# A change to a kernel

A Trainium2 kernel in Tile. Each change is traced through the code before it is run; then its result is given, and at the end why.

## The inputs

From the reference program:

~~~python
D_MODEL = 1024
BATCH = 1
SEQ = 1024
DEPTH = 1
MLA_HEADS = 8
MLA_Q_LORA = 256
MLA_KV_LORA = 128
MLA_NOPE_DIM = 64
MLA_ROPE_DIM = 32
MLA_V_DIM = 64
ROPE_THETA = 10000.0
Q_BLOCK = 128
SC_DIM = 256
SC_WIDTH = 3
SSD_HEADS = 4
SSD_HEAD_DIM = 64
SSD_GROUPS = 2
SSD_STATE = 128
SSD_CONV_WIDTH = 4
SSD_CHUNK = 128
FFN_DIM = 2816
FFN_CONV_WIDTH = 3
NORM_EPS = 1e-6
MLA_QK_DIM = MLA_NOPE_DIM + MLA_ROPE_DIM
MLA_OUT = MLA_HEADS * MLA_V_DIM
SSD_DIM = SSD_HEADS * SSD_HEAD_DIM
SSD_CONV_DIM = SSD_DIM + 2 * SSD_GROUPS * SSD_STATE
SSD_IN = SSD_DIM + SSD_CONV_DIM + SSD_HEADS
IN_WIDTHS = (MLA_Q_LORA, MLA_KV_LORA, MLA_ROPE_DIM, SC_DIM, SC_DIM, SC_DIM, SSD_IN)
IN_SPLITS = tuple(int(v) for v in np.cumsum(IN_WIDTHS)[:-1])
D_IN = sum(IN_WIDTHS)
D_MIX = MLA_OUT + SC_DIM + SSD_DIM
N_HEADS_A = 4
HEAD_DIM_A = 64
W_A = N_HEADS_A * 2 * HEAD_DIM_A
N_HEADS_B = 4
HEAD_DIM_B = D_MODEL // 8
W_B = N_HEADS_B * HEAD_DIM_B
CONV_W = 4
MLSTM_CHUNK = 64
EPS = 1e-6
def setup_inputs(seed=0):
    out = dict(first_inputs(seed))
    for name, value in second_inputs(seed + 1).items():
        if name != "x":
            out[name + "_2"] = value
    return out
def setup_inputs(seed=0):
    import zlib
    import numpy as np
    out = dict(_drawn_inputs(seed))
    spreads = {}
    factors = {'norm_ffn_pre': 2.82,
     'norm_ffn_post': 11.037,
     'mla_q_norm': 8.0,
     'mla_kv_norm': 8.0,
     'ssd_conv_b': 7.781,
     'ssd_dt_bias': 22.368,
     'ssd_norm': 30.112,
     'norm_a_2': 111.666,
     'norm_b_2': 96.828,
     'ssd_a_log': 8.0,
     'ffn_conv_b': 4.972,
     'norm_post_2': 13.955}
    for name, (base, spread) in spreads.items():
        noise = np.random.default_rng([zlib.crc32(name.encode()), seed]).standard_normal(out[name].shape)
        drawn = base * np.exp(spread * noise) if base else spread * noise
        out[name] = __import__('jax').numpy.asarray(drawn.astype(out[name].dtype))
    for name, factor in factors.items():
        out[name] = (out[name] * factor).astype(out[name].dtype)
    return out
~~~

## The kernel

This version passes the check below. Parts that the changes do not touch are left out, as marked.

~~~python
import itertools
import math
from contextlib import ExitStack
import numpy as np
import concourse.bass as bass
import concourse.tile as tile
from concourse import mybir
from concourse.masks import make_identity
from concourse._compat import with_exitstack
F32 = mybir.dt.float32
F32R = mybir.dt.float32r
BF16 = mybir.dt.bfloat16
I32 = mybir.dt.int32
# ... lines 14 to 16 left out
PSUM = bass.MemoryType.PSUM
P = 128
S = 1024
D = 1024
NT = 8
EPS = 1e-6
NEG = -1e30
MLA_SCALE = 96.0 ** -0.5
INV_FREQ = [float(v) for v in (1.0 / np.power(np.float64(10000.0), np.arange(0, 32, 2) / 32.0)).astype(np.float32)]
@with_exitstack
def tile_two_blocks(ctx: ExitStack, tc: tile.TileContext, A: dict, out: bass.AP):
    nc = tc.nc
    x_in = A["x"][0]
    out2 = out[0]
    cp = ctx.enter_context(tc.tile_pool(name="const", bufs=1))
    sm = ctx.enter_context(tc.tile_pool(name="small", bufs=6))
    wp = ctx.enter_context(tc.tile_pool(name="wts", bufs=6))
    ap = ctx.enter_context(tc.tile_pool(name="arena", bufs=33))
    dp = ctx.enter_context(tc.tile_pool(name="dram", bufs=1, space=bass.MemoryType.DRAM))
    uid = [0]
    def nm(s):
        uid[0] += 1
        return f"{s}_{uid[0]}"
    def act_tile(shape, s="t", dt=F32):
        return ap.tile(shape, dt, tag="a", name=nm(s))
    def ex_tile(shape, s="ex"):
        return ap.tile(shape, F32, tag="ex", name=nm(s), bufs=4)
    def pt_tile(shape, s="pT", dt=F32):
        return ap.tile(shape, dt, tag="pT", name=nm(s), bufs=5)
    def ss_tile(shape, s="ss"):
        return ap.tile(shape, F32, tag="ssw", name=nm(s), bufs=2)
    def small(n, s="s"):
        return sm.tile([P, n], F32, tag=f"s{n}", name=nm(s))
    def mm(o, l, r, start, stop):
        nc.tensor.matmul(o, l, r, start=start, stop=stop)
# ... lines 52 to 58 left out
    identb = cp.tile([P, P], BF16, name="identb")
# ... lines 60 to 62 left out
    def tri(name, dt, fill_base, step_x, step_y, op, fill):
        t = cp.tile([P, P], dt, name=name)
        nc.gpsimd.memset(t, fill_base)
        nc.gpsimd.affine_select(out=t, in_=t, pattern=[[step_y, P]], compare_op=op, fill=fill, base=0,
                                channel_multiplier=step_x)
        return t
    cmask = tri("cmask", BF16, 0.0, 1, -1, ALU.is_ge, NEG)
# ... lines 70 to 86 left out
        return wp.tile(shape, dt, tag="hl", name=nm(s))
    def raw_tile(shape):
        return wp.tile(shape, F32, tag="raw", name=nm("raw"), bufs=2)
# ... lines 90 to 92 left out
    def wunit(srcs, kt, n, arena=False):
        mk = act_tile if arena else hl_tile
        raw = raw_tile([P, kt, n])
# ... lines 96 to 103 left out
    class HT:
        def __init__(self):
            self.t = {}
        def put(self, hf, j):
            if (hf, j) not in self.t:
                self.t[hf, j] = (act_tile([P, 2, 512], "hh", F32R), act_tile([P, 2, 512], "hl", F32R))
# ... lines 110 to 114 left out
    def norm_stages(get, gain, H, mk=None, on_pool=0):
        st = {}
        def n1(t):
            xt = get(t)
            xn = (mk or ex_tile)([P, D], "xn")
            ss = small(1)
            nc.scalar.activation(out=xn, in_=xt, func=AF.Square, accum_out=ss)
# ... lines 122 to 128 stand in the diff
                nc.vector.scalar_tensor_tensor(out=xn, in0=xt, scalar=r, in1=gain, op0=ALU.mult, op1=ALU.mult)
        def n3(t):
            hf, o = t // 4, (t % 4) * P
            xn = st.pop(t)[1]
            if callable(H):
                return H(t, xn)
            for q in range(2):
# ... lines 136 to 138 left out
                for j in range(2):
                    hi, lo = H.put(hf, 2 * q + j)
                    nc.scalar.copy(hi[:, :, o:o + P], pt[:, 2 * j:2 * j + 2, :])
                    nc.vector.tensor_tensor(out=lo[:, :, o:o + P], in0=pt[:, 2 * j:2 * j + 2, :],
                                            in1=hi[:, :, o:o + P].bitcast(F32), op=ALU.subtract)
        return n1, n2, n3
    def p_tr(shape=None):
        return ps.tile(shape or [P, 512], F32, tag="tp", name=nm("tp"), bufs=2)
    hooks = []
    def halfway():
        if hooks:
            hooks.pop()()
    def fm_mm(pt, w, H, kt):
        hi, lo = w
        for hf in range(2):
# ... lines 154 to 160 left out
    def tm_mm(o, units, H, t, some=range(8)):
        hf, c = t // 4, (t % 4) * P
        ks = []
# ... lines 164 to 172 left out
    class Pairs:
# ... lines 174 to 186 left out
                r = act_tile([P, 8, P], "raw")
# ... lines 188 to 219 left out
        def pieces(self, pt):
# ... lines 221 to 238 left out
            add = lambda o, x: nc.vector.tensor_tensor(out=o, in0=pt, in1=x, op=ALU.add)
# ... lines 240 to 250 left out
            else:
                add(f(1, 0), f(1, 0))
                add(f(7, 1), f(7, 1))
                t_ = u.pop((p, 1))
# ... lines 255 to 260 left out
        def result(self, p, which):
            return self.u.pop((p, (3, 7)[which]))
        def run(self, ps, done, also={}):
            due = []
            while self.done < len(self.seq):
                p, n = self.step(ps.tile([P, 512], F32, tag="m", name=nm("m")))
                if due:
                    due.pop(0)()
# ... lines 269 to 274 left out
    def tm_weights(w, cols, kc, arena=False):
        units = []
        n = sum(c1 - c0 for c0, c1 in cols)
        k = 0
        while k < 8:
            kk = min(kc, 8 - k)
            units.append(wunit([w[k * P:(k + kk) * P, c0:c1] for c0, c1 in cols], kk, n, arena))
            k += kk
        return units
# ... lines 284 to 298 stand in the diff
        nc.vector.tensor_scalar(out=nb, in0=mx[:, 0:1], scalar1=mx[:, 1:2] if n > 512 else -scale, scalar2=-scale if n > 512 else None,
                                op0=ALU.max if n > 512 else ALU.mult, **({"op1": ALU.mult} if n > 512 else {}))
        st[key] = (pts, nb)
    def soft_exp(st, key, ex, scale):
        pts, nb = st[key]
        sums = small(2, "sum")
        for i, (pt, b, w) in enumerate(pts):
            nc.scalar.activation(out=ex[:, b:b + w], in_=pt[:, 0:w], func=AF.Exp, scale=scale, bias=nb, accum_out=sums[:, i:i + 1])
        st[key] = (ex, sums, len(pts))
    def soft_rs(st, key):
        ex, sums, m = st[key]
# ... lines 310 to 314 left out
    c1 = ExitStack()
    cp1 = c1.enter_context(tc.tile_pool(name="const1", bufs=1))
    feat = cp.tile([P, 14 * 8 + 4 * 44], F32, name="feat")
    with tc.tile_pool(name="psA", bufs=3, space=PSUM) as ps:
# ... lines 319 to 368 left out
        ang, rn, tt, c_tm, s_tm, ns_tm = [trig[:, i] for i in range(6)]
# ... lines 370 to 384 left out
        def a_nm(t):
# ... lines 386 to 389 left out
            ct, st, nst = c_tm[:, t, :], s_tm[:, t, :], ns_tm[:, t, :]
# ... lines 391 to 398 left out
        def a_tr(t):
# ... lines 400 to 410 left out
            c0 = t * P
# ... lines 412 to 414 left out
        def rotary():
# ... lines 416 to 426 left out
            nc.vector.tensor_scalar(out=rn, in0=rn, scalar1=12582912.0, scalar2=None, op0=ALU.subtract)
# ... lines 428 to 437 left out
            nc.scalar.activation(out=tt, in_=ang, func=AF.Abs)
            nc.vector.tensor_scalar(out=tt, in0=tt, scalar1=-1.0, scalar2=math.pi / 2, op0=ALU.mult, op1=ALU.add)
            nc.scalar.activation(out=c_tm, in_=tt, func=AF.Sin)
        def rotary_q():
            cst = ss_tile([P, 8, P], "cst")
            nc.vector.memset(cst[:, :, 0:64], 0.0)
            nc.vector.tensor_copy(cst[:, :, 64:80], c_tm)
# ... lines 445 to 450 stand in the diff
            nc.vector.tensor_copy(CS[64:128, :], pt[64:128, :])
        def params():
            rows = tmp_tile([8, 8, P], "rows")
            rows2 = tmp_tile([8, 6, P], "rows2")
            rows3 = tmp_tile([44, 4, P], "rows3")
            nc.gpsimd.memset(rows, 0.0)
            nc.gpsimd.memset(rows2, 0.0)
            dq = nc.sync
            dq.dma_start(out=rows[:8, 0:4, :], in_=A["conv_qk_2"][0].rearrange("w (m p) -> m w p", p=P))
            dq.dma_start(out=rows[:6, 4:8, :], in_=A["ssd_conv_w"][0].rearrange("w (m p) -> m w p", p=P))
            dq.dma_start(out=rows2[:6, 0:1, :], in_=A["ssd_conv_b"].rearrange("w (m p) -> m w p", p=P))
            dq.dma_start(out=rows2[:2, 1:4, :], in_=A["sc_conv_w"][0].rearrange("w (m p) -> m w p", p=P))
            dq.dma_start(out=rows2[:4, 4:5, :], in_=A["norm_a_2"].rearrange("w (m p) -> m w p", p=P))
            dq.dma_start(out=rows2[:4, 5:6, :], in_=A["norm_b_2"].rearrange("w (m p) -> m w p", p=P))
            dq.dma_start(out=rows3[:44, 0:3, :], in_=A["ffn_conv_w"][0].rearrange("w (m p) -> m w p", p=P))
            dq.dma_start(out=rows3[:44, 3:4, :], in_=A["ffn_conv_b"].rearrange("w (m p) -> m w p", p=P))
            pt = ps.tile([P, 1024], F32, tag="p2", name="featp")
            spec = [(rows, i) for i in range(8)] + [(rows2, i) for i in range(6)]
            for i, (r, j) in enumerate(spec):
                nc.tensor.transpose(out=pt[:, i * 8:i * 8 + 8], in_=r[:, j, :], identity=ident[:8, :8])
            nc.vector.tensor_copy(feat[:, 0:112], pt[:, 0:112])
            pt = p_tr()
            for j in range(4):
# ... lines 474 to 481 stand in the diff
        zs = [act_tile([P, 4, 256], "zs") for _ in range(2)]
        def z_mm(t):
            pt = ps.tile([P, 1024], F32, tag="p2", name=nm("pz"))
            tm_mm(pt[:, :256], uz, H1, t)
            nc.scalar.activation(out=zs[t // 4][:, t % 4, :], in_=pt[:, :256], func=AF.Silu)
        def skip0(f):
            return lambda t: f(t) if t else None
        def ahead(t):
            if t + 4 < NT:
# ... lines 491 to 509 stand in the diff
            mix[j] = [act_tile([P, 2, 512], "mix") for _ in range(2)]
        mix_alloc(2)
        mix_alloc(3)
        ahead_w = {}
        def prefetch(c0):
            ahead_w[c0] = wunit([w_in[:, c0:c0 + P]], 8, P)
        def fm_unit(w, c0, H):
            u = ahead_w.pop(c0)
# ... lines 518 to 520 left out
        def conv_taps(acc, src, wf, width, m):
            for d in range(1, width):
                nc.vector.scalar_tensor_tensor(out=acc[:, d:S], in0=src[:, 0:S - d], scalar=wf(width - 1 - d, m),
                                               in1=acc[:, d:S], op0=ALU.mult, op1=ALU.add)
        xbc = [None] * 6
        ss_tag = ["tp", 2]
        def p_ss():
            return ps.tile([P, 512], F32, tag=ss_tag[0], name=nm("ss"), bufs=ss_tag[1])
# ... lines 529 to 603 left out
        def s_d(i):
# ... lines 605 to 617 left out
            for e in range(2):
# ... lines 619 to 622 left out
                st = pc[:, 3 * P + e * 64:3 * P + (e + 1) * 64]
# ... lines 624 to 701 left out
        V, qk, ktl = [], {}, []
        def project_v(j):
            V.append(act_tile([P, 2, 512], "V"))
            for i, o in enumerate(p_halves()):
                t = 2 * j + i
                th, tl = ckT[0][:, t * P:(t + 1) * P], ckT[1][:, t * P:(t + 1) * P]
                mm(o, th, kvh[:, 1, :], True, False)
                mm(o, th, kvl[:, 1, :], False, False)
                mm(o, tl, kvh[:, 1, :], False, True)
                nc.scalar.copy(V[j][:, i, :], o)
        def project_k(pr):
            if pr < 2:
                ktl.append([act_tile([P, S], "k") for _ in range(2)])
                for k2 in ktl[pr]:
                    nc.scalar.copy(k2[64:96, :], CS[32:64, :])
                    nc.vector.tensor_copy(k2[96:128, :], CS[32:64, :])
            k2 = ktl[pr % 2]
            qk[pr] = ([], k2)
            wh, wl = kvh[:, 0, pr * P:(pr + 1) * P], kvl[:, 0, pr * P:(pr + 1) * P]
            for hf, o in enumerate(p_halves()):
                c = slice(hf * 512, (hf + 1) * 512)
                mm(o, wh, ckT[0][:, c], True, False)
                mm(o, wh, ckT[1][:, c], False, False)
                mm(o, wl, ckT[0][:, c], False, True)
                nc.scalar.copy(k2[0][0:64, c], o[0:64])
                nc.vector.tensor_copy(k2[1][0:64, c], o[64:128])
        def project_q(pr, e):
            q2 = act_tile([P, S], "q")
            h = 2 * pr + e
            hi, lo = uq[h // 4]
            for hf, o in enumerate(p_halves()):
                c = slice(hf * 512, (hf + 1) * 512)
                for k in range(2):
                    wh, wl = hi[:, k, h % 4, :], lo[:, k, h % 4, :]
                    rh, rl = cqT[hf][0][:, k, :], cqT[hf][1][:, k, :]
                    mm(o, wh, rh, k == 0, False)
                    mm(o, wh, rl, False, False)
                    mm(o, wl, rh, False, k == 1)
                nc.scalar.copy(q2[0:64, c], o[0:64])
                nc.vector.tensor_tensor(out=q2[64:128, c], in0=o[64:128], in1=CS[64:128, c], op=ALU.mult)
            qk[pr][0].append(q2)
# ... lines 743 to 748 left out
        for q in range(ns):
            fast = q < NQ
            t0 = 2 * q if fast else 2 * NQ + 4 * (q - NQ)
            st = 1 if fast else 2
            t1 = t0 + st
            t2 = t0 + 2 * st
# ... lines 755 to 761 left out
            if q >= 8:
                for j, f in enumerate((s_e, s_f, s_g)):
                    at_turn(t2 + 1 + j, 0, f, q - 8)
        cols = [1440 + m * P for m in (0, 2, 4, 1, 3, 5)] + [c0 + i * P for i in range(2) for c0 in (672, 928, 416)]
        prefetch(cols[0])
        prefetch(cols[1])
        for n_, m in enumerate((0, 2, 4)):
            prefetch(cols[n_ + 2])
            xbc_unit(m)
# ... lines 771 to 778 stand in the diff
            if n_ == 6:
                kvh, kvl = load_kv()
            turn(2 * n_, 0)
            turn(2 * n_, 1)
            hooks.append(lambda: (turn(2 * n_ + 1, 0), turn(2 * n_ + 1, 1)))
# ... lines 784 to 787 left out
    with ExitStack() as ph:
        ps = ph.enter_context(tc.tile_pool(name="psB", bufs=2, space=PSUM, reuse_waits="tile"))
        def p_tp():
            return ps.tile([P, 512], F32, tag="tp", name=nm("tp"), bufs=2)
        def p_av():
            return ps.tile([P, 512], F32, tag="av", name=nm("av"), bufs=1)
        order = [7, 0, 6, 1, 5, 2, 4, 3]
        asteps = [(pr, qt) for pr in range(4) for qt in order]
        at = {}
# ... lines 797 to 803 stand in the diff
            n = (asteps[i][1] + 1) * P
            for e in range(2):
                ex, rs = soft_rs(at, (i, e))
                nc.gpsimd.tensor_scalar(out=ex[:, :n], in0=ex[:, :n], scalar1=rs, scalar2=1.0, op0=ALU.mult, op1=ALU.mult)
        def a_tp(i, e):
            pr, qt = asteps[i]
            ex = at.pop((i, e))[0]
            tl = []
            for b in range(0, qt + 1, 4):
                w = min(4, qt + 1 - b)
# ... lines 814 to 816 left out
                pT = pt_tile([P, 4, P])
                eng = nc.scalar.copy if e == 0 else nc.vector.tensor_copy
                eng(pT[:, 0:w, :], tp[:, :w * P].rearrange("p (a b) -> p a b", b=P))
                tl.append(pT)
            at[i, e, "T"] = tl
        def a_av(i):
            pr, qt = asteps[i]
            pav = p_av()
            for k in range(qt + 1):
# ... lines 826 to 829 left out
        def a_out(i):
            pr, qt = asteps[i]
# ... lines 832 to 865 left out
    with ExitStack() as ph:
        ps = ph.enter_context(tc.tile_pool(name="psC", bufs=3, space=PSUM, reuse_waits="tile"))
# ... lines 868 to 871 left out
        def out_proj(mixed, uo, gain, src, dst, extra, order, late=()):
            st = {}
# ... lines 874 to 922 left out
        def to_blocks(t, xn):
            c = slice((t % 4) * P, (t % 4 + 1) * P)
            pts = []
# ... lines 926 to 948 left out
        def blocks(c):
            f = lambda key, j: [x.bitcast(F32)[:, :, c] for x in HB[key, j]]
            tt = lambda eng, o, x, y, op: eng.tensor_tensor(out=o, in0=x, in1=y, op=op)
# ... lines 952 to 972 left out
    with ExitStack() as ph:
        ps = ph.enter_context(tc.tile_pool(name="psU", bufs=8, space=PSUM, reuse_waits="tile"))
# ... lines 975 to 991 left out
    with ExitStack() as ph:
        ps = ph.enter_context(tc.tile_pool(name="psF", bufs=6, space=PSUM, reuse_waits="tile"))
        KH = 11
        groups = [(2 * i, min(2, KH - 2 * i)) for i in range(6)]
        gq = {}
        def load_g(key, i):
            hf, kh = divmod(key, 2)
            k0, n = groups[i]
            t_ = pt_tile([P, 1, 512], "g") if n == 1 else act_tile([P, 2, 512], "g") if key != 3 else (ex_tile if i < 4 else ss_tile)([P, 2, 512], "g")
# ... lines 1001 to 1003 left out
        def w_block(q, kh, n, i):
            k0, m = groups[i]
            t_ = (raw_tile if q in (2, 3) else lambda shape: act_tile(shape, "raw"))([P, m, 512])
# ... lines 1007 to 1009 left out
        def tt(eng, o, x, y, op=ALU.add):
            eng.tensor_tensor(out=o, in0=x, in1=y, op=op)
# ... lines 1012 to 1020 left out
        def operands(q, i):
# ... lines 1022 to 1025 left out
            else:
# ... lines 1027 to 1029 left out
                elif q == 6:
                    tt(nc.gpsimd, l, l, gq[A11, i], SUB)
                elif q == 3:
                    tt(nc.gpsimd, l, l, gq[A21, i], SUB)
            b11, b12, b21, b22 = [wb.pop((q, i, kh, c), None) for kh in range(2) for c in range(2)]
            if q == 7:
                tt(nc.vector, b22, b22, b12, SUB)
            elif q in (4, 5, 6):
                tt(nc.gpsimd if q == 4 else nc.vector, b12, b12, b11, SUB)
                if q != 5:
                    tt(nc.vector if q == 4 else nc.gpsimd, b22, b22, b12, SUB)
                if q == 4:
                    tt(nc.gpsimd, b21, b21, b22, SUB)
            r = {1: b11, 2: b21, 3: b22, 4: b21, 5: b12, 6: b22, 7: b22}[q]
            parts = []
            for x, mk in ((l, lambda: act_tile([P, n, 512], "g", F32R)), (r, lambda: hl_tile([P, n, 512]))):
                hi, lo = mk(), mk()
                nc.scalar.copy(hi, x)
                tt(nc.vector, lo, x, hi.bitcast(F32), SUB)
                parts += [hi, lo]
            return parts
        yq = {}
        def y_tiles(q):
# ... lines 1053 to 1074 stand in the diff
            nc.sync.dma_start(out=xt, in_=x1d[t * P:(t + 1) * P, :])
            o = ex_tile([P, D], "xo")
            ss = small(2)
            for n in range(2):
# ... lines 1079 to 1081 left out
        def f_2(t, g1):
            xt, o, r, ys = fin[t]
            for n in range(2):
                c = slice(n * 512, (n + 1) * 512)
# ... lines 1086 to 1094 left out
        def finish(s_, t0, every):
            for lag, f in FIN[::-1]:
                t, r = divmod(s_ - lag, every)
                if r == 0 and 0 <= t < 4:
                    f(t0 + t)
# ... lines 1100 to 1105 stand in the diff
            ready[x] = operands(*x)
        for n_, (q, i) in enumerate(dorder):
            if n_ + LOAD < len(dorder):
                loads(*dorder[n_ + LOAD])
            if n_ + 2 < len(dorder):
# ... lines 1111 to 1128 stand in the diff
                    def n1d(t):
# ... lines 1130 to 1137 stand in the diff
    oad, yad = [[dp.tile([P, S], F32, name=f"{n}{h}") for h in range(4)] for n in ("oad", "yad")]
    vd, od = [[dp.tile([S, 256], F32, name=f"{n}{pr}") for pr in range(2)] for n in ("vd", "od")]
    qkd = [dp.tile([P, 4, S], F32, name=f"qkd{pr}") for pr in range(2)]
    zbd = [dp.tile([P, 2, S], F32, name=f"zbd{pr}") for pr in range(2)]
    gd2 = {n: [dp.tile([P, S], F32, name=f"{n}{d}") for d in range(8)] for n in ("ga", "gb")}
    c2 = ExitStack()
    cp2 = c2.enter_context(tc.tile_pool(name="const2", bufs=1, reuse_waits="tile"))
    with ExitStack() as ph:
        ps = ph.enter_context(tc.tile_pool(name="psD", bufs=2, space=PSUM, reuse_waits="tile"))
        def p_tp():
            return ps.tile([P, 512], F32, tag="tp", name=nm("tp"), bufs=2)
        def p_pj():
            return ps.tile([P, 512], F32, tag="pj", name=nm("pj"), bufs=pj_bufs[0])
        pj_bufs = [1]
        sc_bufs[0] = 5
        def unit_half(o, w, hf, ks=range(8)):
            hi, lo = w
            for k in ks:
# ... lines 1156 to 1164 stand in the diff
                        if k == 7:
                            sink(hf, o)
                        yield
            return lambda: wunit([w2[:, c0:c0 + P]], 8, P), run
        def tm_job(c0, sink):
            def run(u):
                for t in range(NT):
                    o = p_sc()
                    for k in range(0, 8, 2):
                        tm_mm(o[:, 0:256], u, H3, t, (k, k + 1))
                        if k == 6:
                            sink(t, o)
                        yield
            return lambda: tm_weights(w2, [(c0, c0 + 256)], 4), run
        def jobs(js):
            nxt = js[0][0]()
            for i, (_, run) in enumerate(js):
                cur = nxt
                if i + 1 < len(js):
                    nxt = js[i + 1][0]()
                yield from run(cur)
        p_tp()
        bc2 = ss_tile([P, 1024], "bc2")
        bcast(A["lambda_qk_2"].rearrange("o a b -> o (a b)"), 256, bc2[:, 0:256])
        bcast(A["b_if_2"], 8, bc2[:, 256:264])
# ... lines 1190 to 1195 left out
        nc.vector.tensor_tensor(out=lam[:, 2:3], in0=lam[:, 1:2], in1=lam[:, 0:1], op=ALU.subtract)
        nc.vector.tensor_scalar(out=lam[:, 2:3], in0=lam[:, 2:3], scalar1=-LAM0, scalar2=None, op0=ALU.add)
        nlam = lam[:, 2:3]
        na8 = cp2.tile([P, 4], F32, name="na8")
# ... lines 1200 to 1219 stand in the diff
        m2T = lf
        C = cp2.tile([P, 2, 129], F32, name="ml_C")
        Cf = C.rearrange("p a b -> p (a b)")
        gA, gB, u1, u2 = t32("ml_gA", P, 32), Cf[0:32, 0:P], Cf[:, P:P + 32], Cf[:, P + 32:P + 64]
        ends, rowE, rowM, mcol, mb, nsel = t32("ml_ends", 2, 32), t32("ml_rowE", 64, 1), t32("ml_rowM", 72, 1), t32("ml_mcol", 1, 32), t32("ml_mb", 68), t32("ml_nsel", 32, 32)
        M2 = []
        def ml_gates():
# ... lines 1227 to 1229 left out
            nc.scalar.activation(out=lf, in_=lf, func=AF.Exp, scale=-1.0)
            yield
            log1p(lf, u1, u2, w_)
            nc.vector.scalar_tensor_tensor(out=v8(lf), in0=fg, scalar=0.0, in1=v8(lf), op0=ALU.min, op1=ALU.subtract)
# ... lines 1234 to 1237 left out
            nc.vector.tensor_tensor(out=v8(w_), in0=ig, in1=v8(bT), op=ALU.subtract)
# ... lines 1239 to 1266 left out
            M2.append(b_)
# ... lines 1268 to 1277 left out
            nc.vector.tensor_tensor(out=win, in0=mbc, in1=m2T, op=ALU.subtract)
            nc.vector.tensor_tensor(out=enm, in0=bT, in1=m2T, op=ALU.add)
            nc.vector.tensor_tensor(out=wk, in0=w_, in1=mlb, op=ALU.subtract)
            nc.vector.tensor_tensor(out=dec, in0=mbc, in1=mlb, op=ALU.subtract)
            nc.scalar.activation(out=win, in_=win, func=AF.Exp)
            nc.scalar.activation(out=enm, in_=enm, func=AF.Exp, scale=-1.0)
            nc.scalar.activation(out=wk, in_=wk, func=AF.Exp)
# ... lines 1285 to 1305 stand in the diff
                nc.scalar.copy(v, o[:, 0:256])
                nc.sync.dma_start(out=dst[t * P:(t + 1) * P, :], in_=v)
            return f
        gts = cp2.tile([P, 8, 8], F32, name="gts")
        VA = {}
        def project_va(j, t):
            n = 264 if j == 0 else 256
            if t // 2 not in VA:
                VA[t // 2] = act_tile([P, 2, 512], "va")
            pt = p_sc()
            tm_mm(pt[:, :n], uv[j], H3, t)
            nc.scalar.copy(VA[t // 2][:, t % 2, j * 256:(j + 1) * 256], pt[:, 0:256])
# ... lines 1318 to 1345 stand in the diff
            n = (dsteps[i][1] + 1) * P
            e0, r0 = soft_rs(dt_, (i, 0))
            nc.gpsimd.tensor_scalar(out=e0[:, :n], in0=e0[:, :n], scalar1=r0, scalar2=1.0, op0=ALU.mult, op1=ALU.mult)
            e1, r1 = soft_rs(dt_, (i, 1))
            nc.vector.tensor_tensor(out=r1, in0=r1, in1=nlam, op=ALU.mult)
            nc.vector.scalar_tensor_tensor(out=e0[:, :n], in0=e1[:, :n], scalar=r1, in1=e0[:, :n], op0=ALU.mult, op1=ALU.add)
            dt_[i, "p"] = e0
        def d_tp(i):
            qt = dsteps[i][1]
            pp = dt_.pop((i, "p"))
            tl = []
            for b in range(0, qt + 1, 4):
                w = min(4, qt + 1 - b)
# ... lines 1359 to 1361 left out
                pT = pt_tile([P, 4, P])
                nc.scalar.copy(pT[:, 0:w, :], tp[:, :w * P].rearrange("p (a b) -> p a b", b=P))
                tl.append(pT)
            dt_[i, "T"] = tl
        def d_av(i):
            h, qt = dsteps[i]
            tl = dt_.pop((i, "T"))
            pav = p_pj()
            for k in range(qt + 1):
                mm(pav[:, 0:P], tl[k // 4][:, k % 4, :], VA[k // 2][:, k % 2, h * P:(h + 1) * P], k == 0, k == qt)
            dt_[i, "o"] = pav
        def d_sq(i):
            pav = dt_[i, "o"]
            on = sm.tile([P, P], F32, tag="on", name=nm("on"), bufs=2)
            ss = small(1)
            nc.scalar.activation(out=on, in_=pav[:, 0:P], func=AF.Square, accum_out=ss)
            dt_[i, "o"] = (pav, on, rstd_of(ss, 1, 1.0 / P))
        def d_on(i):
            pav, on, r = dt_[i, "o"]
            nc.vector.tensor_scalar(out=on, in0=pav[:, 0:P], scalar1=r, scalar2=None, op0=ALU.mult)
            dt_[i, "o"] = on
        def d_out(i):
            h, qt = dsteps[i]
            tp = p_tp()
            nc.tensor.transpose(out=tp[:, 0:P], in_=dt_.pop((i, "o")), identity=ident)
            nc.vector.tensor_scalar(out=oaT[h][:, qt * P:(qt + 1) * P], in0=tp[:, 0:P], scalar1=na8[:, h:h + 1], scalar2=None, op0=ALU.mult)
        nd = len(dsteps)
# ... lines 1389 to 1397 stand in the diff
        def parts(key, j):
            return [x.bitcast(F32) for x in (H3.t[1, j] if key == "12" else B[key, j])]
        def block_of(key, j, x):
            hi, lo = B[key, j] = (act_tile([P, 2, 512], "hh", F32R), act_tile([P, 2, 512], "hl", F32R))
            nc.scalar.copy(hi, x)
            nc.vector.tensor_tensor(out=lo, in0=x, in1=hi.bitcast(F32), op=SUB)
        R = []
        def block_T3():
            for j in range(2):
                (h, l), (h2, l2) = parts("22", j), parts("12", j)
                R.append(raw_tile([P, 2, 512]))
                tt(nc.gpsimd, R[j], h, h2, SUB)
                yield
                tt(nc.gpsimd, R[j], R[j], l, ADD)
                yield
                tt(nc.gpsimd, R[j], R[j], l2, SUB)
                block_of("T3", j, R[j])
                yield
        def block_T2():
            for j in range(2):
                h, l = parts("11", j)
                tt(nc.gpsimd, R[j], R[j], h, ADD)
# ... lines 1420 to 1423 left out
        def blocks_T14():
            for j in range(2):
                (h, l), t_ = parts("22", j), act_tile([P, 2, 512], "T1")
                tt(nc.vector, t_, h, R[j], SUB)
                tt(nc.vector, t_, t_, l, ADD)
                (h, l) = parts("21", j)
                tt(nc.gpsimd, R[j], h, R[j], SUB)
                tt(nc.gpsimd, R[j], R[j], l, ADD)
                block_of("T4", j, R[j])
                block_of("T1", j, t_)
        zcols = [(b_ + i * (P if d == 512 else 256), b_ + i * (P if d == 512 else 256) + d) for (n, i) in zkinds for b_, d in (zbase[n],)]
        Sp = []
        def place(p, n):
            if p == 0:
                if not Sp:
                    Sp.extend(hl_tile([P, 2, 4, P], "S", F32) for _ in range(2))
                i = ("S1", "S2", "S3", "S4").index(n)
                return Sp[i // 2][:, i % 2]
            return act_tile([P, 4, P], "S1") if (p, n) == (1, "S1") else None
        zu = Pairs(w2, zcols, B, place, ((1, 2), (3, 7), (6,), (4,), (5,)))
        zu.hold = 2
        def first_products():
            zu.load(1)
            zu.hold = 6
# ... lines 1448 to 1460 stand in the diff
                n_ = rate[i // 8] if i < nd else DR
                for _ in range(n_ * (j + 1) // 4 - n_ * j // 4):
                    next(fill, None)
# ... lines 1464 to 1496 left out
        for _ in fill:
            pass
        zu.hold = len(zu.seq)
        for _ in tq:
# ... lines 1501 to 1503 left out
    def fetch(br, i, hf):
        if (br, i) not in mw:
            mw[br, i] = wunit([A[("w_a_2", "w_b_2")[br]][0][:, i * 256:(i + 1) * 256]], 4, 256, br == 1 and i > 0)
        if (br, i, hf) not in mgate:
            t_ = mgate[br, i, hf] = act_tile([P, 2, 512], "sg")
# ... lines 1509 to 1511 left out
    def load_ya():
        for hf in range(2):
            for j in range(2):
                t_ = ya[hf, j] = act_tile([P, 2, 512], "ya")
# ... lines 1516 to 1518 left out
        for (hf, j), t_ in ya.items():
            split(t_, *Y[0].put(hf, j))
    ld = {}
    def m_load(pr, c):
        cs = slice(c * P, (c + 1) * P)
        qk = pt_tile([P, 4, P], "qk")
# ... lines 1525 to 1536 left out
    with ExitStack() as ph:
        ps = ph.enter_context(tc.tile_pool(name="psH", bufs=8, space=PSUM, reuse_waits="tile"))
        def act_store(p, which, func, dst):
            def f():
                t_ = zu.result(p, which)
                nc.scalar.activation(out=t_, in_=t_, func=func)
                nc.sync.dma_start(out=dst, in_=t_)
            return f
        def conv_store(p, which, m, dst):
            def f():
                t_ = zu.result(p, which)
                a = zu.u_tile("acc")
                nc.scalar.activation(out=a, in_=t_, func=AF.Identity, scale=f_qk(3, m))
                conv_taps(a, t_, f_qk, 4, m)
                nc.scalar.activation(out=a, in_=a, func=AF.Silu)
                nc.sync.dma_start(out=dst, in_=a)
            return f
        def gate_store(p, which, h):
            def f():
                t_ = zu.result(p, which)
                o = zu.u_tile("oa")
                nc.sync.dma_start(out=o, in_=oad[h])
                nc.scalar.activation(out=t_, in_=t_, func=AF.Silu)
                nc.gpsimd.tensor_tensor(out=t_, in0=t_, in1=o, op=ALU.mult)
                nc.sync.dma_start(out=yad[h], in_=t_)
# ... lines 1562 to 1574 left out
    with ExitStack() as ph:
        ps = ph.enter_context(tc.tile_pool(name="psG", bufs=2, space=PSUM, reuse_waits="tile"))
# ... lines 1577 to 1601 left out
        fill = merge([(0, i, hf) for i in range(4) for hf in range(2)] + [(1, i, 0) for i in range(4)], p_sc)
# ... lines 1603 to 1605 left out
        st = {}
# ... lines 1607 to 1618 left out
        def s1(pr, c):
            qk, vz = ld[pr, c]
# ... lines 1621 to 1636 left out
        def s2(pr, c):
            ws, Sm, kw = st[pr, c]
            qk, vz = ld[pr, c]
# ... lines 1640 to 1681 left out
        def s3(pr, c):
            ws, nd = st.pop((pr, c))
            _, vz = ld.pop((pr, c))
# ... lines 1685 to 1701 left out
        for _ in fill:
            pass
    c2.close()
    with ExitStack() as ph:
        ps = ph.enter_context(tc.tile_pool(name="psE", bufs=2, space=PSUM, reuse_waits="tile"))
        def p_half():
            return ps.tile([P, 512], F32, tag="mh", name=nm("mh"), bufs=4)
        uo2 = load_out("w_out_2", 2)
        g_o2 = gain_tile("norm_post_2")
        for _ in merge([(1, i, 1) for i in range(4)], p_half):
            pass
# ... lines 1713 to 1720 left out
def kernel(**inputs):
# ... lines 1722 to 1724 left out
    arrays, args = {}, {}
    for name in _INS:
        a = np.ascontiguousarray(inputs[name])
        arrays[f"in_{name}_dram"] = a
        args[name] = nc.dram_tensor(f"in_{name}_dram", a.shape, mybir.dt.from_np(a.dtype), kind="ExternalInput").ap()
    out = nc.dram_tensor("out_0_dram", (1, S, D), F32, kind="ExternalOutput").ap()
    with tile.TileContext(nc, schedule_with_timeline_sim=True) as tc:
        tile_two_blocks(tc, args, out)
    r = _run(nc, [arrays], core_ids=[0])
    return r.results[0]["out_0_dram"]
~~~

## The check

Each version is built for the chip and then run in the instruction-level simulator with its race detector on. The run must end, and the outputs must be finite and agree with the reference within bounds. A version can fail by a data race, a semaphore race, a deadlock, NaN or inf, wrong values, a read of memory that it has not written, or a refusal by the build. The simulator fills memory that was never written with NaN and refuses most reads of bytes that still belong to an earlier tile. Tile gives a tile its slot at its first write; tiles of one tag take their slots in the order in which the code first writes them, while other ready work may be reordered; a deadlock over slots is found when the kernel is built. The race detector takes semaphore waits and drains, with what follows from them, as order. Queue order serves between TensorE's matmuls and transposes, except in the row-tile case below; on another engine it does not order a compute instruction's write after an earlier compute instruction's read, whatever the distance. It also counts as data races, when nothing orders them, two engines on one PSUM bank and 32-partition quadrant, reads included; two matmuls from different row tiles of one tiling mode into one bank and quadrant; and two Pool instructions in which different Q7 cores both read or both write the same 16 partitions, the cores being counted from each operand's start partition. A wait on an engine's compute instruction covers its earlier compute instructions. Most reads of SBUF or PSUM bytes last written under another tensor's name are refused, padding included.

## Change 1, to the kernel above

~~~diff
--- before.py
+++ after.py
@@ -122,7 +122,7 @@
             st[t] = (xt, xn, rstd_of(ss, 1, 1.0 / D))
         def n2(t):
             xt, xn, r = st[t]
-            if 0 < t < on_pool:
+            if 2 < t < on_pool:
                 nc.scalar.mul(xn, xt, r)
                 nc.gpsimd.tensor_tensor(out=xn, in0=xn, in1=gain, op=ALU.mult)
             else:
@@ -284,15 +284,17 @@
     sc_bufs = [4]
     def p_sc():
         return ps.tile([P, 512], F32, tag="sc", name=nm("sc"), bufs=sc_bufs[0])
-    def soft_scores(st, key, q, k, n, scale):
+    def soft_scores(st, key, products, n, scale, least=P):
         pts, mx = [], small(2, "mx")
         for b in range(0, n, 512):
             w = min(512, n - b)
-            last = b + w == n
+            c = max(w, least)
             pt = p_sc()
-            mm(pt[:, 0:w], q, k[:, b:b + w], True, not last)
-            if last:
-                mm(pt[:, w - P:w], identb, cmask, False, True)
+            qk = products(b)
+            for i, (q, k) in enumerate(qk):
+                mm(pt[:, 0:c], q, k[:, 0:c], i == 0, i == len(qk) - 1 and (i > 0 or b + w < n))
+                if i == 0 and b + w == n:
+                    mm(pt[:, w - P:w], identb, cmask, False, len(qk) == 1)
             nc.vector.tensor_reduce(out=mx[:, b // 512:b // 512 + 1], in_=pt[:, 0:w], axis=AX.X, op=ALU.max)
             pts.append((pt, b, w))
         nb = small(1, "nb")
@@ -445,6 +447,8 @@
             nc.vector.tensor_copy(cst[:, :, 80:96], c_tm)
             nc.vector.tensor_copy(cst[:, :, 96:112], ns_tm)
             nc.vector.tensor_copy(cst[:, :, 112:128], s_tm)
+            return cst
+        def rotary_t(cst):
             pt = ps.tile([P, 1024], F32, tag="p2", name="csp")
             for t in range(NT):
                 nc.tensor.transpose(out=pt[:, t * P:(t + 1) * P], in_=cst[:, t, :], identity=ident)
@@ -474,8 +478,8 @@
                 nc.tensor.transpose(out=pt[:, j * 44:j * 44 + 44], in_=rows3[:44, j, :], identity=ident[:44, :44])
             nc.vector.tensor_copy(feat[:, 112:112 + 176], pt[:, :176])
         uA = []
-        def split_uA():
-            for k in range(4):
+        def split_uA(ks):
+            for k in ks:
                 uA.append((act_tile([P, 2, 420], "uAh", F32R), act_tile([P, 2, 420], "uAl", F32R)))
                 nc.scalar.copy(uA[k][0], raws[k])
                 (nc.gpsimd if k % 2 else nc.vector).tensor_tensor(out=uA[k][1], in0=raws[k], in1=uA[k][0].bitcast(F32), op=ALU.subtract)
@@ -491,19 +495,22 @@
                 load_x(t + 4)
             if t == 1:
                 uz.extend(tm_weights(w_in, [(1184, 1440)], 4))
+            if t == 4:
+                rot.append(rotary_q())
             if t == 5:
-                rotary_q()
+                rotary_t(rot[0])
             if t == 7:
                 params()
         n1(0)
         n2(0)
+        split_uA(range(2))
         n3(0)
-        split_uA()
+        split_uA(range(2, 4))
         rotary()
         n1 = skip0(n1)
         n2 = skip0(n2)
         n3 = skip0(n3)
-        uz = []
+        uz, rot = [], []
         pipeline(NT, [(3, a_nm), (0, n1), (1, n2), (1, n3), (2, a_mm), (1, ahead), (2, a_sq), (3, a_tr), (3, z_mm)])
         mix = {}
         def mix_alloc(j):
@@ -771,8 +778,8 @@
         ssd_gates()
         sc_gen = short_conv()
         dense = [lambda m=m: xbc_unit(m) for m in (1, 3, 5)] + [lambda: next(sc_gen) for _ in range(6)]
-        dense += [lambda: (project_v(0), project_v(1), halfway(), project_v(2), project_v(3)),
-                  lambda: (project_k(0), project_q(0, 0), halfway(), project_q(0, 1))]
+        dense += [lambda: (project_k(0), project_q(0, 0), halfway(), project_q(0, 1)),
+                  lambda: (project_v(0), project_v(1), halfway(), project_v(2), project_v(3))]
         for n_, f in enumerate(dense):
             if n_ < 7:
                 prefetch(cols[n_ + 5])
@@ -797,7 +804,7 @@
         def a_scores(i, e):
             pr, qt = asteps[i]
             q2, k2 = qk[pr]
-            soft_scores(at, (i, e), q2[e][:, qt * P:(qt + 1) * P], k2[e], (qt + 1) * P, MLA_SCALE)
+            soft_scores(at, (i, e), lambda b: [(q2[e][:, qt * P:(qt + 1) * P], k2[e][:, b:b + 512])], (qt + 1) * P, MLA_SCALE)
         def a_exp(i, e):
             soft_exp(at, (i, e), ex_tile([P, S]), MLA_SCALE)
         def a_norm(i):
@@ -1053,22 +1060,21 @@
             ts_ = [act_tile([P, 2, 512], "y") for _ in range(2)]
             yq[q] = [ts_[t // 2][:, t % 2, :] for t in range(4)]
             return yq[q]
-        def rows_of(q, pts):
+        def rows_of(q, t, pt):
             c = yq.get
-            for t in range(4):
-                if q in (1, 4, 7, 5):
-                    nc.scalar.copy((c(q) or y_tiles(q))[t], pts[t])
-                elif q == 2:
-                    tt(nc.vector, c(1)[t], pts[t], c(1)[t])
-                elif q == 3:
-                    tt(nc.vector, c(5)[t], pts[t], c(5)[t])
-                else:
-                    u2 = pt_tile([P, 512], "u2")
-                    tt(nc.vector, u2, pts[t], c(1)[t])
-                    tt(nc.gpsimd, c(7)[t], c(7)[t], u2)
-                    tt(nc.vector, c(4)[t], c(4)[t], c(7)[t])
-                    tt(nc.gpsimd, c(7)[t], c(7)[t], c(5)[t])
-                    tt(nc.gpsimd, c(5)[t], c(5)[t], u2)
+            if q in (1, 4, 7, 5):
+                nc.scalar.copy((c(q) or y_tiles(q))[t], pt)
+            elif q == 2:
+                tt(nc.vector, c(1)[t], pt, c(1)[t])
+            elif q == 3:
+                tt(nc.vector, c(5)[t], pt, c(5)[t])
+            else:
+                u2 = pt_tile([P, 512], "u2")
+                tt(nc.vector, u2, pt, c(1)[t])
+                tt(nc.gpsimd, c(7)[t], c(7)[t], u2)
+                tt(nc.vector, c(4)[t], c(4)[t], c(7)[t])
+                tt(nc.gpsimd, c(7)[t], c(7)[t], c(5)[t])
+                tt(nc.gpsimd, c(5)[t], c(5)[t], u2)
         fin = {}
         def f_1(t, ys, g1):
             xt = ex_tile([P, D], "xr")
@@ -1100,6 +1106,7 @@
         dorder = [(q, i) for q in (1, 4, 7, 5, 6, 2, 3) for i in range(6)]
         ready = {}
         LOAD = 5
+        G = 2
         for x in dorder[:LOAD]:
             loads(*x)
         for x in dorder[:2]:
@@ -1111,18 +1118,26 @@
                 ready[dorder[n_ + 2]] = operands(*dorder[n_ + 2])
             if i == 0:
                 pts = [ps.tile([P, 512], F32, tag="acc", name=nm("acc")) for _ in range(4)]
-            lh, ll, rh, rl = ready.pop((q, i))
-            for k in range(groups[i][1]):
-                for t in range(4):
-                    c = slice(t * P, (t + 1) * P)
-                    first, last = i == 0 and k == 0, i == 5
-                    mm(pts[t], lh[:, k, c], rh[:, k, :], first, False)
-                    mm(pts[t], lh[:, k, c], rl[:, k, :], False, False)
-                    mm(pts[t], ll[:, k, c], rh[:, k, :], False, last)
+            by_token = q == 3 and i >= 6 - G
+            if q in (2, 3):
+                finish((6 if q == 3 else 0) + i - 1, 4, 2)
             if n_ == len(dorder) - 2:
                 uv = [tm_weights(w2, [(1024, 1280), (4608, 4616)], 3), tm_weights(w2, [(1280, 1536)], 4, arena=True)]
+            if by_token and i < 5:
+                continue
+            some = [(j, k) for j in (range(6 - G, 6) if by_token else (i,)) for k in range(groups[j][1])]
+            for t, (j, k) in ([(t, x) for t in range(4) for x in some] if by_token else [(t, x) for x in some for t in range(4)]):
+                lh, ll, rh, rl = ready[q, j]
+                c = slice(t * P, (t + 1) * P)
+                mm(pts[t], lh[:, k, c], rh[:, k, :], (j, k) == (0, 0), False)
+                mm(pts[t], lh[:, k, c], rl[:, k, :], False, False)
+                mm(pts[t], ll[:, k, c], rh[:, k, :], False, j == 5)
+                if by_token and (j, k) == some[-1]:
+                    rows_of(q, t, pts[t])
+                    finish(t, 0, 1)
             if i == 5:
-                rows_of(q, pts)
+                for t in range(0 if q == 3 else 4):
+                    rows_of(q, t, pts[t])
                 if q == 6:
                     gains += [gain_tile("norm_ffn_post", ss_tile), gain_tile("norm_pre_2", ss_tile)]
                     n1_, n2_, n3_ = norm_stages(lambda t: fin[t], gains[1], H3)
@@ -1130,8 +1145,6 @@
                         n1_(t)
                         nc.scalar.dma_start(out=x2d[t * P:(t + 1) * P, :], in_=fin[t])
                     norm += [n1d, n2_, n3_]
-            if q in (2, 3):
-                finish((6 if q == 3 else 0) + i, 4, 2)
     LAM0 = 0.8 - 0.6 * math.exp(-0.0)
     KS = 128.0 ** -0.5
     oaT = []
@@ -1156,9 +1169,9 @@
                 mm(o, hi[:, k, :], H3.hi(hf, k), k == 0, False)
                 mm(o, hi[:, k, :], H3.lo(hf, k), False, False)
                 mm(o, lo[:, k, :], H3.hi(hf, k), False, k == 7)
-        def fm_job(c0, sink):
+        def fm_job(c0, sink, halves=(0, 1)):
             def run(u):
-                for hf in range(2):
+                for hf in halves:
                     o = p_sc()
                     for k in range(8):
                         unit_half(o, u, hf, (k,))
@@ -1200,20 +1213,23 @@
         nc.vector.tensor_scalar(out=na8, in0=feat[:, 96:100], scalar1=1.0 - LAM0, scalar2=None, op0=ALU.mult)
         zkinds = [("za", i) for i in range(2)] + [("qk", h) for h in range(4)] + [("zb", i) for i in range(2)] + [(n, i) for n in ("ga", "gb") for i in range(4)]
         zbase = {"za": (1536, P), "qk": (2048, 512), "zb": (4096, P), "ga": (4616, P), "gb": (5640, P)}
-        seqi = act_tile([P, S], "seqi", I32)
-        nc.gpsimd.iota(seqi, pattern=[[1, S]], base=0, channel_multiplier=0)
-        seqf = act_tile([P, S], "seqf")
-        nc.vector.tensor_copy(seqf, seqi)
-        bufs = []
-        def qk_tiles():
-            qA, qB, kA, kB = [act_tile([P, S], "dqk") for _ in range(4)]
-            for tl, (z0, r0, r1) in ((qA, (64, 64, 96)), (qB, (0, 0, 32)), (kA, (64, 64, 96)), (kB, (0, 0, 32))):
-                nc.gpsimd.memset(tl[z0:z0 + 64, :], 0.0)
-                if tl is qA or tl is qB:
-                    nc.vector.tensor_copy(tl[r0:r0 + 1, :], seqf[r0:r0 + 1, :])
-                    nc.gpsimd.memset(tl[r1:r1 + 1, :], 1.0)
-            bufs.append((qA, qB, kA, kB))
-        qk_tiles()
+        QH, KH = {}, {}
+        ROWS = ((slice(0, 64), slice(64, 128), 64), (slice(64, 128), slice(0, 64), 0))
+        def dqk_tile(rows):
+            t_ = act_tile([P, 2, 512], "dqk", F32R)
+            if rows:
+                for e, (_, o, _) in enumerate(ROWS):
+                    nc.gpsimd.memset(t_.bitcast(F32)[o, e, :], 0.0)
+            return t_
+        def q_tiles(hf):
+            QH[hf] = [dqk_tile(i) for i in range(2)]
+        def k_tiles(hf, i):
+            t_ = KH[hf, i] = [dqk_tile(j) for j in range(2)]
+            seqi = pt_tile([P, 512], "seqi", I32)
+            nc.gpsimd.iota(seqi, pattern=[[1, 512]], base=hf * 512, channel_multiplier=0)
+            for e, (_, _, z) in enumerate(ROWS):
+                nc.vector.tensor_copy(t_[1][z:z + 1, e, :], seqi[z:z + 1, :])
+                nc.gpsimd.memset(t_[1].bitcast(F32)[z + 32:z + 33, e, :], 1.0)
         def t32(name, n=32, p=P):
             return cp2.tile([p, n], F32, name=name)
         lf, w_, bT, win, enm, wk, dec = [t32(f"ml_{i}") for i in range(7)]
@@ -1285,21 +1301,25 @@
             nc.scalar.activation(out=dec, in_=dec, func=AF.Exp)
             nc.vector.tensor_scalar(out=wk, in0=wk, scalar1=KS, scalar2=None, op0=ALU.mult)
             nc.vector.tensor_scalar(out=nsel, in0=ident[0:32, 0:32], scalar1=-1.0, scalar2=None, op0=ALU.mult)
-        def diff_sinks(h):
-            qA, qB, kA, kB = bufs[h % 2]
+        def q_sink(h):
             sl8 = 8.0 * 2.0 ** (-2.0 * (h + 1))
-            for tl, r0, r1 in ((kA, 64, 96), (kB, 0, 32)):
-                nc.gpsimd.memset(tl[r0:r0 + 1, :], -sl8)
-                nc.gpsimd.tensor_scalar(out=tl[r1:r1 + 1, :], in0=seqf[r1:r1 + 1, :], scalar1=sl8, scalar2=1.0, op0=ALU.mult, op1=ALU.mult)
-            def sink(a, b):
-                def f(hf, o):
-                    c = slice(hf * 512, (hf + 1) * 512)
-                    nc.scalar.copy(a[0:64, c], o[0:64])
-                    nc.vector.tensor_copy(b[64:128, c], o[64:128])
-                return f
-            return sink(qA, qB), sink(kA, kB)
-        def diff_qk(h):
-            return [fm_job(c0 + h * P, f) for c0, f in zip((0, 512), diff_sinks(h))]
+            def f(hf, o):
+                q1, q2 = QH[hf]
+                for e, (v, u, z) in enumerate(ROWS):
+                    nc.scalar.copy(q1[v, e, :], o[v])
+                    nc.vector.tensor_tensor(out=q1[u, e, :], in0=o[v], in1=q1[v, e, :].bitcast(F32), op=ALU.subtract)
+                    nc.gpsimd.tensor_copy(q2[v, e, :], q1[v, e, :].bitcast(F32))
+                    nc.gpsimd.memset(q2.bitcast(F32)[z:z + 1, e, :], sl8)
+                    nc.gpsimd.tensor_scalar(out=q2[z + 32:z + 33, e, :], in0=KH[hf, 0][1].bitcast(F32)[z:z + 1, e, :], scalar1=-sl8, scalar2=1.0, op0=ALU.mult, op1=ALU.mult)
+            return f
+        def k_sink(h):
+            def f(hf, o):
+                k1, k2 = KH[hf, h % 2]
+                for e, (v, u, _) in enumerate(ROWS):
+                    nc.scalar.copy(k1[v, e, :], o[v])
+                    nc.vector.tensor_tensor(out=k2[v, e, :], in0=o[v], in1=k1[v, e, :].bitcast(F32), op=ALU.subtract)
+                    nc.scalar.copy(k1[u, e, :], o[v])
+            return f
         def keep_rows(dst):
             def f(t, o):
                 v = act_tile([P, 256], "vo")
@@ -1318,28 +1338,31 @@
             if j == 0:
                 nc.vector.tensor_tensor(out=gts[:, t, :], in0=pt[:, 256:264], in1=bc2[:, 256:264], op=ALU.add)
         for i in range(8):
-            finish(i, 0, 1)
+            if i < 5:
+                finish(4 + i, 0, 1)
             project_va(i // 4, 4 + i % 4)
         first_units = [wunit([w2[:, c0:c0 + P]], 8, P, True) for c0 in (0, 512)]
-        first_sinks = diff_sinks(0)
         def half_units(hf):
-            for w, sink in zip(first_units, first_sinks):
+            for w, sink in zip(first_units, (q_sink(0), k_sink(0))):
                 o = p_sc()
                 unit_half(o, w, hf)
                 sink(hf, o)
+        q_tiles(1)
+        k_tiles(1, 0)
+        KH[1, 1] = KH[1, 0]
         half_units(1)
-        finish(8, 0, 1)
         for i in range(8):
             project_va(i // 4, i % 4)
+        q_tiles(0)
+        k_tiles(0, 0)
         half_units(0)
-        qk_tiles()
-        dsteps = [(h, qt) for h in range(4) for qt in order]
+        k_tiles(0, 1)
+        dsteps = [(h, qt) for h in range(4) for qt in (7, 4, 6, 5, 3, 0, 2, 1)]
         dt_ = {}
         def d_scores(i, e):
             h, qt = dsteps[i]
-            qA, qB, kA, kB = bufs[h % 2]
-            q, k = ((qA, kA), (qB, kB))[e]
-            soft_scores(dt_, (i, e), q[:, qt * P:(qt + 1) * P], k, (qt + 1) * P, 0.125)
+            c = slice(qt % 4 * P, (qt % 4 + 1) * P)
+            soft_scores(dt_, (i, e), lambda b: [(q[:, e, c], k[:, e, :]) for q, k in zip(QH[qt // 4], KH[b // 512, h % 2])], (qt + 1) * P, 0.125, 256)
         def d_exp(i, e):
             soft_exp(dt_, (i, e), ex_tile([P, S], "dex") if e == 0 else ss_tile([P, S], "dex"), 0.125)
         def d_comb(i):
@@ -1389,9 +1412,12 @@
         mg_ = ml_gates()
         vo = [[keep_rows(vd[pr]) for pr in range(2)], [keep_rows(od[pr]) for pr in range(2)]]
         vo_jobs = [lambda c0=c0, pr=pr, n=n: [tm_job(c0 + pr * 256, vo[n][pr])] for n, c0 in enumerate((3072, 3584)) for pr in range(2)]
-        heads = [lambda h=h: diff_qk(h + 1) + vo_jobs[h]() for h in range(3)] + [vo_jobs[3]]
+        heads = []
+        for h in range(3):
+            heads += vo_jobs[h]() + [fm_job(512 + (h + 1) * P, k_sink(h + 1)), fm_job((h + 1) * P, q_sink(h + 1), (1, 0))]
+        heads += vo_jobs[3]()
         rate = [8, 8, 8, 4]
-        DR, T0, NP, HI = 3, 24, 8, 32
+        DR, T0, NP, HI = 3, 22, 10, 32
         B = {(key, j): H3.t[hf, q + j] for key, hf, q in (("11", 0, 0), ("21", 0, 2), ("22", 1, 2)) for j in range(2)}
         tt = lambda eng, o, x, y, op: eng.tensor_tensor(out=o, in0=x, in1=y, op=op)
         ADD, SUB = ALU.add, ALU.subtract
@@ -1448,13 +1474,10 @@
             for _ in range(NP):
                 yield from zu.pieces(p_sc())
         tq = itertools.chain(block_T3(), block_T2())
-        fill = iter(())
+        fill = jobs(heads)
         for i in range(nd + 4):
             if i < nd and i % 8 == 0:
                 oaT.append(act_tile([P, S], "oaT"))
-                for _ in fill:
-                    pass
-                fill = jobs(heads[i // 8]())
                 if i == 24:
                     fill = itertools.chain(fill, first_products())
             def adv(j):
~~~

### Trace

1. The diff, in order.
 - `n2`: tokens 1 and 2 of Pool-assisted norms move to VectorE.
 - `soft_scores`: takes a list of products and a least width. It writes `pt[:, 0:c]` in a "sc" PSUM bank.
 - `rotary_q` is split in two, with `cst` (tag "ssw") carried in `rot`. `split_uA` is done in two parts.
 - `dense`: K/Q and V projections swap places.
 - `rows_of` works per token. `G = 2` defers group (3,4), and `finish` moves before the matmuls with argument `i - 1`.
 - `fm_job` takes `halves`.
 - The differential Q/K tiles become F32R [P,2,512] in `QH` and `KH` (tag "a"). `seqi` moves to tag "pT".
 - The sinks, the second-half `finish` calls, `dsteps`, `heads`, `T0` and `NP` change, and the per-head drain of `fill` goes.

2. `soft_scores` with MLA. There is one product and least is 128, so c = w. For n = 1024, b = 0 gives start True, stop True. For b = 512 the product has stop False and the mask has stop True. These are the old flags.

3. `soft_scores` with two products. i = 0 has start True, stop False. The mask adds with stop False, and i = 1 adds over 0:c with stop True. At qt = 0, w = 128 and c = 256, inside the 512-column `k[:, e, :]` and the bank. The reduction still reads 0:w only. The two `b` calls evaluate the lambda at once, so no late binding arises. This closes.

4. Algebra of the split. For e = 0, v = 0:64, u = 64:128, z = 64. q1 holds hi in v and lo in u, and k1 holds hi in both, giving (hi+lo)·khi. q2·k2 gives qhi·klo plus `sl8`·position in row 64 and -`sl8`·query position in row 96. The old row signs multiplied query position by -sl8 and key position by +sl8, the same sum. `sl8` is 2, 0.5, 0.125 and 0.03125, and positions stay below 1024, so products are short in mantissa. Only lo·lo is dropped.

5. Are all rows of q2 and k2 written? `dqk_tile(1)` clears u for both e under the tile's own name. The sinks fill v, and rows z and z+32 follow. In q1 and k1 the sinks write v and u. The first matmul read is in `d_scores`, after both halves. No hole is left.

6. Operand legality. `o` is PSUM and is read by ScalarE and VectorE only. Pool reads `q1` and `KH`, both SBUF. VectorE takes one PSUM and one SBUF input at the same start partition. The write at 96 overlaps the Pool clear of 64:128 under a differently counted core, but it overlaps the same bytes, and Tile waits on such a WAW; the old code cleared 64:128 and then wrote row 96 on Pool as well. Memset through `bitcast(F32)` writes values exact at reduced precision. The Trainium skill does not say what a builder check on F32R operands demands.

7. Reuse of QH and KH without drains. Each of the first three heads yields 32 for `tm_job`, 16 for K and 16 for Q, 64 in all. Eight steps at rate 8 give 64. K half 0 sinks at yield 40 into `KH[0, (h+1)%2]`. K half 1 sinks at 48, after qt 7, 4, 6, 5 (steps 0 to 3) have used it. Q half 1 sinks at 56 and Q half 0 at 64, at the end of step 7. For head 1 the K half 0 target is `KH[0,0]`, last read at step 7. The exact place of `d_scores` among the `adv` calls is left out. The old drain at the top of i % 8 == 0 agrees with scores at step i, and the last `adv` carries yields 63 and 64. The count closes, the interleaving being unseen.

8. Arena slots. The old code used `seqi`, `seqf` and 8 "dqk" tiles, 10 in all. The new code uses 4 for Q and 6 for K, 10 in all, each 4 KiB. Peak before the loop: H3 16, VA 4, first units 4, Q/K 8, giving 32 of 33. The `uv` second unit (4) ends before `q_tiles(0)`. Before that: 16 + 4 + 4 + 4 + 4 = 32. This fits. With `T0 = 22`, T3 wants up to 4 more around steps 24 to 27, when `KH[0,0]`, and later `QH[1]` and `KH[1]`, come free. The lines that pace `tq` are left out, so no cycle is shown.

9. The early hunks. `cst` is written at t = 4 and transposed at t = 5, and `rot` exists before `pipeline`. `split_uA` keeps its k order. The swapped projections use `kvh`, loaded at n_ = 6, and are called at 9 and 10. `KH = {}` replaces the integer only after the FFN phase has read it.

10. By-token FFN tail. At i = 4, q = 3 `continue` skips the matmuls. At i = 5 `some` holds four (j,k) pairs: (4,0), (4,1), (5,0) and `groups[5][1]` = 1, so it is in fact three. For t = 0 the first matmul has `(j, k) == (0, 0)` False and adds to groups 0 to 3. At (5,0) `rows_of` and `finish(t, 0, 1)` run. Products (3,4) and (3,5) stay in `ready` and hold 4 of 6 "hl" slots, and their reads need no `uv` tile. No cycle.

11. `finish` for tokens 4 to 7. Old: `finish((6 if q == 3 else 0) + i, 4, 2)` ran s = 0 to 11. New: `... + i - 1` runs s = -1 to 10. At s = -1, `s_ - lag` is negative, so nothing runs. At s = 0 to 10 the old calls are kept. s = 11 is called nowhere, since the calls inside the token loop use t0 = 0.

12. Is s = 11 needed? With every = 2 it runs stage t = (11 - lag)/2, valid below 4 only for lag ≥ 5. Lag 5 gives t = 3, token 7. `FIN` is left out, so its lags have to be read off the other call. For tokens 0 to 3 the old code ran s = 0 to 7 in a loop and then a separate `finish(8, 0, 1)`. With every = 1, s = 8 does something only if 8 - lag ≤ 3, again lag ≥ 5. The new code also keeps s = 8 by `if i < 5: finish(4 + i, 0, 1)`. The printed calls therefore point to a stage of lag 5, for which both old ranges, 11 = 6 + 5 and 8 = 3 + 5, are exact. A greatest lag of 4 would leave s = 8 as a dead call.

13. What the loss does. The deepest stage would be `n3_`, which writes `H3` at `hf, o = t // 4, (t % 4) * P`. For token 7 that is hf = 1, columns 384:512 of hi and lo. `project_va(0, 7)` at i = 3 reads those columns through `tm_mm`, and `half_units(1)` reads them too. No other printed writer fills them, so the matmul would take bytes still holding an earlier tile or never written.

14. Weighing. Steps 2 to 10 close, apart from the unseen pacing and the F32R memset check. The dropped s = 11 is the one place where a formerly made call has no successor, and it would fail on every schedule. It rests on lag 5 being in `FIN`, which is inferred and not printed. If the greatest lag is 4, the riskiest access is the refill of `QH[0]` at yield 64, closed by the 64-yield count. The forecast is a refused read of the unwritten H3 columns of token 7, with moderate confidence.

Verdict before the run: it reads memory that it has not written, or goes out of bounds (chance of passing: 42 in 100).

### Result

The version passed the check.

## Why change 1 passed

A near version deadlocked:

~~~text
DeadlockException: Deadlock detected!
Tile va_2203_11313 (needed by I-11339, InstTensorCopy from kernel.py::1340) is waiting for a slot of tag 'a' of pool 'arena' (bufs=33); all of that tag's slots are held by dqk_2154_10874, dqk_2156_10878, dqk_2158_10886, dqk_2159_10893, dqk_2160_10894, dqk_2161_10897, dqk_2162_10898, hh_2060_10403, hh_2062_10407, hh_2065_10416, hh_2067_10420, hh_2164_10926, hh_2166_10930, hh_2169_10939, hh_2171_10943, hl_2061_10404, hl_2063_10408, hl_2066_10417, hl_2068_10421, hl_2165_10927, hl_2167_10931, hl_2170_10940, hl_2172_10944, va_2176_10958, va_2186_11058, whi_2121_10687, whi_2124_10693, whi_2196_11237 [cut]
[cut]
~~~

From that version to this one (the hunks that bear on the fault; 3 others are left out):

~~~diff
--- before.py
+++ after.py
@@ -1222,16 +1222,13 @@
                     nc.gpsimd.memset(t_.bitcast(F32)[o, e, :], 0.0)
             return t_
-        def dqk_tiles():
-            seqi = act_tile([P, S], "seqi", I32)
-            nc.gpsimd.iota(seqi, pattern=[[1, S]], base=0, channel_multiplier=0)
-            for hf in range(2):
-                QH[hf] = [dqk_tile(i) for i in range(2)]
-                for i in range(2 - hf):
-                    t_ = KH[hf, i] = [dqk_tile(j) for j in range(2)]
-                    for e, (_, _, z) in enumerate(ROWS):
-                        nc.vector.tensor_copy(t_[1][z:z + 1, e, :], seqi[z:z + 1, hf * 512:(hf + 1) * 512])
-                        nc.gpsimd.memset(t_[1].bitcast(F32)[z + 32:z + 33, e, :], 1.0)
-            KH[1, 1] = KH[1, 0]
-        dqk_tiles()
+        def q_tiles(hf):
+            QH[hf] = [dqk_tile(i) for i in range(2)]
+        def k_tiles(hf, i):
+            t_ = KH[hf, i] = [dqk_tile(j) for j in range(2)]
+            seqi = pt_tile([P, 512], "seqi", I32)
+            nc.gpsimd.iota(seqi, pattern=[[1, 512]], base=hf * 512, channel_multiplier=0)
+            for e, (_, _, z) in enumerate(ROWS):
+                nc.vector.tensor_copy(t_[1][z:z + 1, e, :], seqi[z:z + 1, :])
+                nc.gpsimd.memset(t_[1].bitcast(F32)[z + 32:z + 33, e, :], 1.0)
         def t32(name, n=32, p=P):
             return cp2.tile([p, n], F32, name=name)
@@ -1351,8 +1348,14 @@
                 unit_half(o, w, hf)
                 sink(hf, o)
+        q_tiles(1)
+        k_tiles(1, 0)
+        KH[1, 1] = KH[1, 0]
         half_units(1)
         for i in range(8):
             project_va(i // 4, i % 4)
+        q_tiles(0)
+        k_tiles(0, 0)
         half_units(0)
+        k_tiles(0, 1)
         dsteps = [(h, qt) for h in range(4) for qt in (7, 4, 6, 5, 3, 0, 2, 1)]
         dt_ = {}
~~~

A tight place is tag 'a' of the arena, `bufs=33`, before the head loop. Tile's rule decides it: a slot is taken at the first write.

The near version called `dqk_tiles()` first, and its memsets gave the zero-row tiles of half 0 slots early. At the stop the message shows 7 dqk, 8 hh, 8 hl, 2 va and 3 whi tiles, 28 in all, with 5 cut. The numbering puts dqk 2154, 2156 and 2158 as half 0's second tiles and 2159 to 2162 as half 1's four. The cut five are likely the rest of the eight weight tiles, those of `uv[1]` and `first_units`. That makes 16 + 7 + 2 + 8 = 33, so the third `va` tile had no slot, while `first_units` is held until `half_units(0)`, written after it.

Here only `q_tiles(1)` and `k_tiles(1, 0)` precede the `project_va` loop: 16 + 4 + 8 + 4 = 32. After it `uv[1]` gives back 4, `q_tiles(0)` and `k_tiles(0, 0)` take 4, again 32. `k_tiles(0, 1)` stands after `half_units(0)`, which frees the `first_units` tiles. `seqi` also left tag 'a'. The near version differs in three further hunks that are not printed, and no run separates those, but the held tiles match the allocation order.

On a chip. No chip run of this version is shown, and a pass in the simulator leaves that open.

The trace in hindsight. Step 12 went wrong. It read "The printed calls therefore point to a stage of lag 5" out of `finish(8, 0, 1)`, assuming that no call is idle, though it had itself named a dead call as the alternative. With a lag of 5, the new range ending at s = 10 would skip token 7; the pass therefore shows that no needed stage has it. The printed stages `f_1`, `f_2`, `n1d`, `n2_`, `n3_` are five, which fit lags 0 to 4, and then s = 8 and s = 11 run nothing. Steps 13 and 14 built the unwritten H3 columns on that inference and fall with it.

Step 8 counted the real risk correctly, 32 of 33 twice, but the last step did not rank it as the riskiest place.

Step 7 has a slip: `k_sink(1)` writes `KH[0, 1]`, which no earlier step read. `KH[0, 0]` is the target for head 2. Step 10 first says four pairs, then rightly three.

To carry over. When tiles sharing one tag are created in a new order, count the slots held at each first write, including tiles that an early memset makes live. When a staged helper loses its last call, a call in the old code is no proof that the call did any work.
